# A change to a kernel

A Trainium2 kernel in Tile for eight cores. Each change is traced through the code before it is run; then its result is given, and at the end why.

## The inputs

From the reference program:

~~~python
D_MODEL = 1024
BATCH = 1
SEQ = 2048
DEPTH = 1
GRID_W = 64
HEAD_DIM = 64
ATTN_WIDTH = D_MODEL // 2
N_HEADS = ATTN_WIDTH // HEAD_DIM
N_KV_HEADS = max(1, N_HEADS // 4)
KV_WIDTH = N_KV_HEADS * HEAD_DIM
CONV_CH = D_MODEL - ATTN_WIDTH
CONV_GROUPS = 8
CONV_GROUP_DIM = CONV_CH // CONV_GROUPS
MIX_WIDTH = ATTN_WIDTH + CONV_CH
IN_COLS = ATTN_WIDTH + 2 * KV_WIDTH + 2 * CONV_CH
CONV_WIDTH = 31
FFN_CONV_WIDTH = 3
D_FF = (11 * D_MODEL // 4 + 127) // 128 * 128
ROPE_THETA = 10000.0
ROPE_FREQS = HEAD_DIM // 4
Q_BLOCK = 128
EPS = 1e-6
ALPHA = (2.0 * DEPTH) ** 0.25
BETA = (8.0 * DEPTH) ** -0.25
kernel_name = "hybrid_attn_conformer_convffn_deepnorm_adaln"
_first_inputs = setup_float32
_narrow_inputs = setup_float32
~~~

The reference program's inputs, by name, type and shape, before any split over the cores:

~~~text
x: bfloat16 [1, 2048, 1024]
c: bfloat16 [1, 1024]
w_ada: bfloat16 [1, 1024, 6144]
b_ada: bfloat16 [1, 6144]
w_in: bfloat16 [1, 1024, 1792]
q_norm_g: bfloat16 [1, 64]
k_norm_g: bfloat16 [1, 64]
conv_dw_w: bfloat16 [1, 31, 512]
conv_dw_b: bfloat16 [1, 512]
conv_ln_g: bfloat16 [1, 512]
conv_ln_b: bfloat16 [1, 512]
w_conv_pw2: bfloat16 [1, 512, 512]
attn_out_g: bfloat16 [1, 8, 64]
conv_out_g: bfloat16 [1, 8, 64]
w_o: bfloat16 [1, 1024, 1024]
ln1_g: bfloat16 [1, 1024]
ln1_b: bfloat16 [1, 1024]
w_up: bfloat16 [1, 1024, 5632]
ffn_dw_w: bfloat16 [1, 3, 5632]
ffn_dw_b: bfloat16 [1, 5632]
w_down: bfloat16 [1, 2816, 1024]
ln2_g: bfloat16 [1, 1024]
ln2_b: bfloat16 [1, 1024]
~~~

## The kernel

This version passes the check below. Parts that the changes do not touch are left out, as marked.

~~~python
from contextlib import ExitStack
import numpy as np
import concourse.bass as bass
import concourse.tile as tile
from concourse import libnrt, mybir
f32 = mybir.dt.float32
f32r = mybir.dt.float32r
bf = mybir.dt.bfloat16
AF = mybir.ActivationFunctionType
ALU = mybir.AluOpType
AX = mybir.AxisListType
PSUM = bass.MemoryType.PSUM
# ... lines 13 to 18 left out
def _tables():
    s = 2048
    inv = (10000.0 ** (-np.arange(16, dtype=np.float32) / np.float32(16))).astype(np.float32)
    t = np.arange(s)
    ar = (t // 64).astype(np.float32)[:, None] * inv
    ac = (t % 64).astype(np.float32)[:, None] * inv
    ang = np.concatenate([ar, ar, ac, ac], 1)
    ang = np.concatenate([ang, ang], 1).T
    cs = np.stack([np.cos(ang), np.sin(ang)], 1).astype(np.float32)
    rt = np.zeros((128, 128), np.float32)
    for b in range(0, 128, 32):
        for d in range(16):
            rt[b + 16 + d, b + d] = -1.0
            rt[b + d, b + 16 + d] = 1.0
    bo = np.zeros((128, 128), np.float32)
    bo[:64, :64] = 1 / 64
    bo[64:, 64:] = 1 / 64
    mk = np.ones((8, 128, 2), np.float32)
    mk[0, :, 0] = 0
    mk[7, :, 1] = 0
    id32 = np.tile(np.eye(32, dtype=np.float32), (4, 1))
    neg = np.zeros((128, 2), np.float32)
    neg[64, 0] = neg[0, 1] = -1.0
    consts = np.concatenate([np.eye(128, dtype=np.float32), rt, bo, id32, neg], 1)
    return np.ascontiguousarray(cs), np.ascontiguousarray(consts), mk
def weave(main, side, lo=0, hi=None):
    n = len(main) if hi is None else hi
    done = 0
    for i, step in enumerate(main):
        step()
        want = len(side) if i >= n - 1 else max(0, (i + 1 - lo)) * len(side) // max(1, n - lo)
        while done < want:
            side[done]()
            done += 1
    for k in range(done, len(side)):
        side[k]()
def kernel(tc, ins, outs):
    nc = tc.nc
    out = outs[0]
    PE, DVE, ACT, POOL, SP = nc.tensor, nc.vector, nc.scalar, nc.gpsimd, nc.sync
    pid = nc.partition_id()
    cs_np, const_np, mk_np = _tables()
    cs_d = nc.inline_tensor(cs_np)
    const_d = nc.inline_tensor(const_np)
    mk_d = nc.inline_tensor(mk_np)
    x = ins["x"][0]
    w_in = ins["w_in"][0].rearrange("(k p) n -> p k n", p=128)
    es = ExitStack()
    pool = lambda name, **kw: es.enter_context(tc.tile_pool(name=name, **kw))
    P = pool("pers", bufs=1)
    WU = pool("wup", bufs=3)
    W = pool("work", bufs=2)
    DR = es.enter_context(tc.tile_pool(name="dram", bufs=1, space=bass.MemoryType.DRAM))
    PS = ExitStack()
    ps = PS.enter_context(tc.tile_pool(name="ps1", bufs=1, space=PSUM))
    T = lambda shape, dt, name: P.tile(shape, dt, name=name)
    ring = {"b": ["s0", "s1", "s2"], "m": ["m0", "m1", "m2"], "x": ["x0"], "f": ["m0", "m1", "m2", "x0"], "pv": ["pv"]}
    def pt_(kind, name, shape, dt=f32):
        tag = ring[kind].pop(0)
        ring[kind].append(tag)
        return ps.tile(list(shape), dt, name=name, tag=tag, bufs=1)
    def pb(name, shape=(128, 512), dt=f32):
        return pt_("b", name, shape, dt)
    def px(name, shape=(128, 512), dt=f32):
        return pt_("x", name, shape, dt)
    MAN = ExitStack()
    MAN.enter_context(tc.manual_schedule(engines={mybir.EngineType.PE, mybir.EngineType.DVE, mybir.EngineType.Activation,
                                                  mybir.EngineType.Pool, mybir.EngineType.SP}))
    E1 = ExitStack()
    e1 = E1.enter_context(tc.tile_pool(name="e1", bufs=1, side="right"))
    E0 = ExitStack()
    e0 = E0.enter_context(tc.tile_pool(name="e0", bufs=1, side="right"))
    AT = ExitStack()
    at = AT.enter_context(tc.tile_pool(name="at", bufs=1))
    A_ = lambda shape, dt, name: at.tile(shape, dt, name=name)
    cc_t = T([128, 1], bf, "c_sb")
    SP.dma_start(out=cc_t[:], in_=ins["c"].rearrange("o p -> p o"))
    xo = T([128, 2, 1024], bf, "xo")
    wada = e0.tile([128, 2048], bf, name="wada")
    for t in range(2):
        SP.dma_start(out=xo[:, t, :], in_=x[bass.ds(pid * 256 + t * 128, 128), :])
    SP.dma_start(out=wada[:], in_=ins["w_ada"][0][:, 0:2048])
# ... lines 101 to 120 stand in the diff
    onet = T([128, 1], f32, "onet")
    DVE.memset(onet[:], 1.0)
    nhalf = T([128, 8], f32, "nhalf")
    POOL.memset(nhalf[:], -0.5)
    EG = T([128, 10, 16], bf, "EG")
    POOL.memset(EG[:], 0.0)
    ones512b = T([128, 128], bf, "ones512b")
    DVE.memset(ones512b[:], 1 / 512)
    vown = A_([128, 2, 2, 65], bf, "vown")
    DVE.memset(vown[:, :, :, 64:65], 1.0)
    mpad = A_([128, 2, 4, 65], f32r, "mpad")
    DVE.memset(mpad[:].bitcast(f32), 0.0)
    mB = A_([128, 2, 4], f32r, "mB")
    se = T([128, 1], f32, "se")
    DVE.tensor_scalar(se[:], cc_t[:], -43.0, None, op0=ALU.max)
    ACT.activation(se[:], se[:], AF.Exp, scale=-1.0)
    DVE.tensor_scalar(se[:], se[:], 1.0, None, op0=ALU.add)
    sr = T([128, 1], f32, "sr")
    DVE.reciprocal(sr[:], se[:])
    sc = T([128, 1], f32, "sc")
    DVE.tensor_tensor(sc[:], cc_t[:], sr[:], op=ALU.mult)
    shl = T([128, 2], bf, "shl")
    DVE.tensor_copy(shl[:, 0:1], sc[:])
    DVE.tensor_tensor(shl[:, 1:2], sc[:], shl[:, 0:1], op=ALU.subtract)
    KA = A_([128, 8, 256], f32r, "KA")
    KB = A_([128, 8, 256], f32r, "KB")
    qa = A_([128, 4, 256], f32r, "qa")
# ... lines 148 to 156 stand in the diff
        ve = W.tile([128, 1], f32, name="ve", bufs=3)
        rs = W.tile([128, 1], f32, name="rs", bufs=3)
        DVE.tensor_scalar(ve[0:rows, :], mv[0:rows, 1:2], EPS, None, op0=ALU.add)
        POOL.tensor_tensor(rs[0:rows, :], ve[0:rows, :], nhalf[0:rows, 0:1], op=ALU.pow)
        return mv, rs
    def stats_b(mv, rs, rows=128):
        nb = W.tile([128, 1], f32, name="nb", bufs=3)
        DVE.scalar_tensor_tensor(nb[0:rows, :], mv[0:rows, 0:1], -1.0, rs[0:rows, :], op0=ALU.mult, op1=ALU.mult)
        return nb
    def bn(st, src, h, rows=128):
        DVE.bn_stats(st[0:rows, h, :], src[:, h * 512:h * 512 + 512])
    new_st = lambda: W.tile([128, 2, 6], f32, name="st6", bufs=3)
    mod = T([128, 48], f32, "mod")
    mod1 = T([128, 16], f32, "mod1")
    vec = T([128, nrow1], f32, "vec")
    identb = T([128, 128], bf, "identb")
    def mod_mm(lo, hi, wsrc):
        n = hi - lo
        pm = (pb if lo == 0 else px)("pmod")
        for m in range(n):
            PE.matmul(pm[:, 2 * m:2 * m + 2], lhsT=wsrc[:, m * 128:m * 128 + 128], rhs=shl[:], start=True, stop=True)
        part = T([128, n], f32, f"part{lo}")
        DVE.tensor_reduce(part[:], pm[:, 0:2 * n].rearrange("p (m t) -> p m t", t=2), axis=AX.X, op=ALU.add)
        return part
    def mod_gather(lo, hi, part):
        allp = T([128, 8, hi - lo], f32, f"allp{lo}")
        with tc.collective(replica_groups=G8, shared_outs=[allp[:]], sems=1) as cc:
            cc.remote_dma_broadcast_einops(allp[:], part[:], remote_sem=cc.sems[0], repeat="R p f -> S p R f")
            cc.wait_inc(cc.sems[0], 16, acquire=[allp[:]])
        return allp
    def mod_sum(lo, hi, allp):
        DVE.tensor_reduce(mod[:, lo:hi], allp[:].rearrange("p r m -> p m r"), axis=AX.X, op=ALU.add)
        DVE.tensor_tensor(mod[:, lo:hi], mod[:, lo:hi], vec[:, lo:hi], op=ALU.add)
    xn = e0.tile([128, 2, 1024], f32r, name="xn")
    st0, st1 = new_st(), new_st()
    bn(st0, xo[:, 0, :], 0)
    bn(st0, xo[:, 0, :], 1)
    m0 = stats_a(st0)
    bn(st1, xo[:, 1, :], 0)
    nb0 = stats_b(*m0)
    ACT.activation(xn[:, 0, :], xo[:, 0, :], AF.Identity, bias=nb0[:], scale=m0[1][:])
    bn(st1, xo[:, 1, :], 1)
    m1_ = stats_a(st1)
# ... lines 200 to 246 stand in the diff
    u16 = e1.tile([128, 8, 288], bf, name="u16")
    pqk = pb("pq")
    for i, d in enumerate((0, 4, 1, 5, 2, 6, 3, 7)):
        pt = ptm[d // 2][:, d % 2, :]
        if d < 4:
            ACT.activation(u32[:, d, :], pt, AF.Identity, bias=mod[:, d:d + 1], scale=mod1[:, d:d + 1])
        else:
            DVE.tensor_scalar(u32[:, d, :], pt, mod1[:, d:d + 1], mod[:, d:d + 1], op0=ALU.mult, op1=ALU.add)
        PE.matmul(pqk[:, 0:256], lhsT=wqk[:, d, 512:640], rhs=u32[:, d, :], start=i == 0, stop=i == 7)
# ... lines 256 to 261 stand in the diff
        ACT.activation(sq[:, 0:n], pq[:, 0:n], AF.Square)
        og = off[gname]
        if n == 256:
            DVE.tensor_scalar(qg[:, 0:n], pq[:, 0:n], vec[:, og:og + 1], None, op0=ALU.mult)
# ... lines 266 to 276 stand in the diff
        if last:
            ACT.preload_act_table_set("exp_and_others")
        nt = n // 256
        v3 = lambda ap: ap[:, 0:n].rearrange("p (j t) -> p j t", t=256)
        cosb = cs[:, 0:1, :].to_broadcast([128, nt, 256])
        sinb = cs[:, 1:2, :].to_broadcast([128, nt, 256])
        t1 = qw.tile([128, 512], f32, name="t1", bufs=1)
        t2 = qw.tile([128, 512], f32, name="t2", bufs=1)
        (DVE if n == 256 else POOL).tensor_tensor(v3(t1), v3(qg[:].bitcast(f32)), cosb, op=ALU.mult)
# ... lines 286 to 329 stand in the diff
        DVE.tensor_copy(vown[:, :, :, 0:64], pvv[:])
# ... lines 331 to 339 stand in the diff
        if ch < 3:
            POOL.tensor_copy(wt[:, 0, :, 0:1], VA[:, 0, 0, 0, 0:1].unsqueeze(1).to_broadcast([128, 2, 1]))
        for vg in range(2):
            SP.dma_start(out=wt[:, :, vg, :], in_=wup[:, :, vg * 2816 + ch * 256:vg * 2816 + ch * 256 + 256])
        return wt
    wadb = wqb[:].rearrange("p k n -> p (k n)")
# ... lines 346 to 379 stand in the diff
        js = slice(jp * 2, jp * 2 + 2)
        m4 = W.tile([128, 2, 2, 4], f32, name="m4")
        def step(ji, ch):
            j = jp * 2 + ji
            mxs = [pt_("m", "mx", [128, 512]) for _ in range(2)]
            PE.matmul(mxs[0][:], lhsT=qa[0:64, j, qs],
                      rhs=KA[0:64, ch * 2:ch * 2 + 2, :].rearrange("p r t -> p (r t)"), start=True, stop=True)
            PE.matmul(mxs[1][:], lhsT=qb[64:128, j, qs],
                      rhs=KB[64:128, ch * 2:ch * 2 + 2, :].rearrange("p r t -> p (r t)"), start=True, stop=True)
            for kv in range(2):
                DVE.tensor_reduce(m4[:, ji, kv, ch:ch + 1], mxs[kv][:], axis=AX.X, op=ALU.max)
            if ji == 1 and ch == 3:
                DVE.tensor_reduce(mpad[:, qt, js, 64], m4[:, :, 0, :], axis=AX.X, op=ALU.max)
                DVE.tensor_reduce(mB[:, qt, js], m4[:, :, 1, :], axis=AX.X, op=ALU.max)
        def rows():
            pmx = px("pmx", (128, 4, 128))
            for ji in range(2):
                PE.matmul(pmx[0:65, ji, :], lhsT=mpad[:, qt, jp * 2 + ji, :], rhs=ident, start=True, stop=True)
            for ji in range(2):
                PE.matmul(pmx[0:1, 2 + ji, :], lhsT=mB[:, qt, jp * 2 + ji:jp * 2 + ji + 1], rhs=ident, start=True, stop=True)
# ... lines 400 to 438 stand in the diff
    e2 = E2.enter_context(tc.tile_pool(name="e2", bufs=1, side="right"))
    E3 = ExitStack()
    e3 = E3.enter_context(tc.tile_pool(name="e3", bufs=1, side="right"))
    wpw = e3.tile([128, 4, 512], bf, name="wpw")
    for c in range(2):
        for r in range(2):
            SP.dma_start(out=wpw[64 * c:64 * c + 64, 2 * r:2 * r + 2, :],
                         in_=ins["w_conv_pw2"][0].rearrange("(u c r i) n -> c r i u n", u=2, c=2, r=2)[c, r])
    wo = e2.tile([128, 8, 1024], bf, name="wo")
    wo_d = ins["w_o"][0]
    SP.dma_start(out=wo[:, 4:8, :], in_=wo_d[512:1024, :].rearrange("(k p) n -> p k n", p=128))
    for kv in range(2):
        SP.dma_start(out=wo[kv * 64:kv * 64 + 64, 0:4, :],
                     in_=wo_d[kv * 256:kv * 256 + 256, :].rearrange("(j d) n -> d j n", d=64))
    hc = e3.tile([128, 4, 256], bf, name="hc")
    pc = []
    def conv_begin():
        ring["m"] = ["m0", "m1", "m2"]
        ring["m"].pop()
        pc.append(px("pc0", (128, 2, 256)))
        pc.append(ps.tile([128, 2, 256], f32, name="pc1", tag="m2", bufs=1))
    def conv_end():
        for r in range(2):
            for u in range(2):
                q = 2 * r + u
                o_ = off["conv_dw_b"] + q
                if r:
                    DVE.tensor_scalar(hc[:, q, :], pc[r][:, u, :], vec[:, o_:o_ + 1], None, op0=ALU.add)
                else:
                    ACT.activation(hc[:, q, :], pc[r][:, u, :], AF.Identity, bias=vec[:, o_:o_ + 1])
        ring["m"] = ["m0", "m1", "m2"]
    def taps(u, lo, hi):
        for t in range(lo, hi):
            for c in range(2):
                for r in range(2):
                    PE.matmul(pc[r][64 * c:64 * c + 64, u, :], lhsT=dgw[64 * r:64 * r + 64, 2 * u + c, t, :],
                              rhs=hT[64 * r:64 * r + 64, 2 * u + c, 1 + t:257 + t], start=t == 0, stop=t == 30,
                              tile_position=(64 * r, 64 * c))
    cuts = [0, 4, 8, 12, 16, 20, 24, 28, 31]
    conv = [conv_begin] + [lambda u=u, i=i: taps(u, cuts[i], cuts[i + 1]) for u in range(2) for i in range(8)]
    def gates():
        mod_sum(16, 48, allp1)
        DVE.tensor_scalar(mod1[:, 8:16], mod[:, 32:40], 1.0, None, op0=ALU.add)
        gcol = T([128, 2, 8], f32r, "gcol")
        DVE.tensor_copy(gcol[:, 0, :], mod[:, 16:24])
        DVE.tensor_copy(gcol[:, 1, :], mod[:, 40:48])
        pgt = px("pgt", (16, 128))
        PE.transpose(pgt[:].bitcast(f32r), gcol[:].rearrange("p a b -> p (a b)"), ident)
        grow = T([16, 128], bf, "grow")
        ACT.copy(grow[:], pgt[:])
        gdram = DR.tile([16, 128], bf, name="gdram")
        SP.dma_start(out=gdram[:], in_=grow[:])
        SP.dma_start(out=gate[:].rearrange("p a b -> p (a b)"),
                     in_=gdram[:].rearrange("a b -> (a b)").partition_broadcast(128))
    gate = T([128, 2, 1024], bf, "gate")
    gb = e2.tile([128, 4, 1024], bf, name="gb")
    rows2 = e3.tile([88, 2, 128], bf, name="rows2")
    wd0 = e2.tile([128, 11, 1024], bf, name="wd0")
    wdd = ins["w_down"][0].rearrange("(k p) n -> p k n", p=128)
    def late_loads():
        for i, n in enumerate(("ln1_g", "ln1_b", "ln2_g", "ln2_b")):
            SP.dma_start(out=gb[:, i, :], in_=ins[n][0].partition_broadcast(128))
        SP.dma_start(out=rows2[0:44, 0, :], in_=ins["ffn_dw_b"][0].rearrange("(r p) -> r p", p=128))
        for i, (a, b) in enumerate([(44, 0), (0, 1), (44, 1)]):
            SP.dma_start(out=rows2[a:a + 44, b, :], in_=ins["ffn_dw_w"][0, i, :].rearrange("(r p) -> r p", p=128))
        SP.dma_start(out=wd0[:], in_=wdd[:, 0:11, :])
    def wo_scale(k, h):
        hs_ = slice(h * 512, h * 512 + 512)
        POOL.tensor_tensor(wo[:, k, hs_], wo[:, k, hs_], gate[:, 0, hs_], op=ALU.mult)
    cen = e3.tile([128, 4, 256], bf, name="cen")
    csq = e3.tile([128, 4, 256], bf, name="csq")
    hs = e3.tile([128, 4, 256], bf, name="hs")
    V = {}
    def c_mean():
        V["mu"] = px("pmu")
        for g in range(4):
            PE.matmul(V["mu"][:, 0:256], lhsT=ones512b[:], rhs=hc[:, g, :], start=g == 0, stop=g == 3)
    def c_cen(g):
        DVE.tensor_tensor(cen[:, g, :], hc[:, g, :], V["mu"][:, 0:256], op=ALU.subtract)
        ACT.activation(csq[:, g, :], cen[:, g, :], AF.Square)
    def c_var():
        pva = px("pva", (128, 2))
        for t in range(2):
            for g in range(4):
                PE.matmul(pva[:, t:t + 1], lhsT=csq[:, g, t * 128:t * 128 + 128], rhs=ones512b[:, 0:1], start=g == 0, stop=g == 3)
        va = e3.tile([128, 2], f32, name="va")
        DVE.tensor_scalar(va[:], pva[:], EPS, None, op0=ALU.add)
        V["vr"] = e3.tile([128, 2], f32, name="vr")
        POOL.tensor_tensor(V["vr"][:], va[:], nhalf[:, 0:2], op=ALU.pow)
    def c_bc():
        V["rs"] = prs = px("prs", (128, 256))
        for t in range(2):
            dg = e3.tile([128, 128], bf, name="dgt", bufs=2)
            DVE.tensor_scalar(dg[:], identb[:], V["vr"][:, t:t + 1], None, op0=ALU.mult)
            PE.matmul(prs[:, t * 128:t * 128 + 128], lhsT=onesb[:], rhs=dg[:], start=True, stop=True)
        V["rsb"] = e3.tile([128, 256], bf, name="rsb")
        ACT.copy(V["rsb"][:], prs[:])
    def c_norm(g):
        cn = e3.tile([128, 256], bf, name="cn", bufs=2)
        POOL.tensor_tensor(cn[:], cen[:, g, :], V["rsb"][:], op=ALU.mult)
        hn = e3.tile([128, 256], bf, name="hn", bufs=2)
        og, ob = off["conv_ln_g"] + g, off["conv_ln_b"] + g
        DVE.tensor_scalar(hn[:], cn[:], vec[:, og:og + 1], vec[:, ob:ob + 1], op0=ALU.mult, op1=ALU.add)
        sg = e3.tile([128, 256], f32, name="sgc", bufs=2)
        ACT.activation(sg[:], cn[:], AF.Tanh, scale=vech[:, g:g + 1], bias=vech[:, 4 + g:5 + g])
        V[g] = (hn, sg)
    def c_silu(g):
        hn, sg = V[g]
        DVE.scalar_tensor_tensor(hs[:, g, :], sg[:], 1.0, hn[:], op0=ALU.add, op1=ALU.mult)
    conv_ln = [c_mean] + [lambda g=g: c_cen(g) for g in range(4)] + [c_var, lambda: None, c_bc, lambda: c_norm(0), lambda: c_norm(1),
               lambda: (c_silu(0), c_norm(2)), lambda: (c_silu(1), c_norm(3)), lambda: (c_silu(2), c_silu(3))]
    def pw_a(t):
        V["pw"] = pw = px("ppw")
        for k in range(4):
            PE.matmul(pw[:], lhsT=hs[:, k, t * 128:t * 128 + 128], rhs=wpw[:, k, :], start=k == 0, stop=k == 3)
        V["yw"] = yw = e3.tile([128, 512], f32, name="yw")
        V["sq"] = sq = e3.tile([128, 512], f32, name="sqw")
        ACT.activation(sq[:], pw[:], AF.Square)
        DVE.tensor_copy(yw[:], pw[:])
    def pw_b(t):
        ss = e3.tile([128, 8], f32, name="wss")
        DVE.tensor_reduce(ss[:], V["sq"][:].rearrange("p (g d) -> p g d", d=64), axis=AX.X, op=ALU.add)
        DVE.tensor_scalar(ss[:], ss[:], 1 / 64, 4 * EPS, op0=ALU.mult, op1=ALU.add)
        V["wr"] = wr = e3.tile([128, 8], f32, name="wrr")
        POOL.tensor_tensor(wr[:], ss[:], nhalf[:], op=ALU.pow)
    def pw_c(t):
        V["yn"] = yn = e3.tile([128, 512], bf, name="yn")
        DVE.tensor_tensor(yn[:].rearrange("p (g d) -> p g d", d=64), V["yw"][:].rearrange("p (g d) -> p g d", d=64),
                          V["wr"][:].unsqueeze(2).to_broadcast([128, 8, 64]), op=ALU.mult)
    def pw_d(t):
        ptt = px("pty", (128, 4, 128), bf)
        for g in range(4):
            PE.transpose(ptt[:, g, :], V["yn"][:, g * 128:g * 128 + 128], identb[:])
        for g in range(4):
            og = off["conv_out_g"] + g
            ACT.activation(mixT[:, 4 + g, t * 128:t * 128 + 128], ptt[:, g, :], AF.Copy, scale=vec[:, og:og + 1])
# ... lines 575 to 578 left out
    def attend(qt, jp):
        qs = slice(qt * 128, qt * 128 + 128)
        js = slice(jp * 2, jp * 2 + 2)
        po = pt_("pv", "po", [128, 2, 2, 65], f32)
        pts = {}
        D = {}
        def step(kt):
            if kt < 16:
                pst = pb("pst")
                for kv, (KK, qq) in enumerate(((KA, qa), (KB, qb))):
                    PE.matmul(pst[:, kv * 256:kv * 256 + 256], lhsT=KK[:, kt // 2, (kt % 2) * 128:(kt % 2) * 128 + 128],
                              rhs=qq[:, js, qs], start=True, stop=True)
                pt = W.tile([128, 2, 2, 128], bf, name="pT", tag="pT", bufs=6)
                ACT.activation(pt[:].rearrange("p a b c -> p (a b c)"), pst[:], AF.Exp, scale=0.125)
                pts[kt] = pt
            if kt >= LAG:
                k2 = kt - LAG
                pt = pts.pop(k2)
                for kv in range(2):
                    for ji in range(2):
                        PE.matmul(po[:, kv, ji, :], lhsT=pt[:, kv, ji, :], rhs=VA[:, k2 // 2, k2 % 2, kv, :],
                                  start=(k2 == 0 and kv == 0 and ji == 0), stop=(k2 == 15 and kv == 1 and ji == 1),
                                  skip_group_check=True)
        def fa():
            D["osb"] = osb = W.tile([128, 2, 2, 65], f32, name="osb")
            ACT.copy(osb[:], po[:])
            D["sq"] = sq = W.tile([128, 2, 2, 65], f32, name="osq")
            ACT.activation(sq[:], osb[:], AF.Square)
        def fb():
            sq = D["sq"]
            ss = W.tile([128, 2, 2], f32, name="oss")
            DVE.tensor_reduce(ss[:], sq[:, :, :, 0:64], axis=AX.X, op=ALU.add)
            l2 = W.tile([128, 2, 2], f32, name="ol2")
            DVE.tensor_scalar(l2[:], sq[:, :, :, 64], EPS, None, op0=ALU.mult)
            DVE.scalar_tensor_tensor(ss[:], ss[:], 1 / 64, l2[:], op0=ALU.mult, op1=ALU.add)
            D["rr"] = rr = W.tile([128, 2, 2], f32, name="orr")
            POOL.tensor_tensor(rr[:].rearrange("p a b -> p (a b)"), ss[:].rearrange("p a b -> p (a b)"), nhalf[:, 0:4],
                               op=ALU.pow)
        def fc():
            ot = W.tile([128, 2, 2, 64], bf, name="ot")
            DVE.tensor_tensor(ot[:].rearrange("p j v d -> p v j d"), D["osb"][:, :, :, 0:64],
                              D["rr"][:].unsqueeze(3).to_broadcast([128, 2, 2, 64]), op=ALU.mult)
            ptt = px("ptt", (128, 2, 128), bf)
            for ji in range(2):
                PE.transpose(ptt[:, ji, :], ot[:, ji, :, :].rearrange("p v d -> p (v d)"), identb[:])
            for ji in range(2):
                og = off["attn_out_g"] + jp * 2 + ji
                ACT.activation(mixT[:, jp * 2 + ji, qs], ptt[:, ji, :], AF.Copy, scale=vec[:, og:og + 1])
        return [lambda kt=kt: step(kt) for kt in range(16 + LAG)], [fa, fb, lambda: None, fc]
    x1 = T([128, 2, 1024], bf, "x1")
    u2 = T([128, 8, 258], bf, "u2")
    def res_ln(psum, resid, gi, dst):
# ... lines 631 to 633 left out
        st = new_st()
        H = lambda h: slice(h * 512, h * 512 + 512)
        def half(h):
            DVE.scalar_tensor_tensor(y[:, H(h)], resid[:, H(h)], ALPHA, psum[h][:], op0=ALU.mult, op1=ALU.add)
            DVE.bn_stats(st[:, h, :], y[:, H(h)])
        def stats():
            R["m"] = stats_a(st)
        def norm():
            mv, rs = R["m"]
            nb = stats_b(mv, rs)
            ACT.activation(xb[:, H(0)], y[:, H(0)], AF.Identity, bias=nb[:], scale=rs[:])
            DVE.tensor_scalar(xb[:, H(1)], y[:, H(1)], mv[:, 0:1], rs[:], op0=ALU.subtract, op1=ALU.mult)
        def aff(h):
            DVE.tensor_tensor(xb[:, H(h)], xb[:, H(h)], gb[:, gi, H(h)], op=ALU.mult)
            DVE.tensor_tensor(dst[h][:], xb[:, H(h)], gb[:, gi + 1, H(h)], op=ALU.add)
        return half, stats, norm, aff
    def post(qt):
        qs = slice(qt * 128, qt * 128 + 128)
        pw = [pt_("m", "pwo", [128, 512]) for _ in range(2)]
        half, stats, norm, aff = res_ln(pw, xo[:, qt, :], 0, [x1[:, qt, 0:512], x1[:, qt, 512:1024]])
        R = {}
        def mm(n, ks):
            for k in ks:
                PE.matmul(pw[n][:], lhsT=mixT[:, k, qs], rhs=wo[:, k, n * 512:n * 512 + 512], start=k == 4, stop=k == 3)
        def aff_bn(h):
            aff(h)
            if h == 1:
                R["st"] = new_st()
            bn(R["st"], x1[:, qt, :], h)
        def st2():
            R["m"] = stats_a(R["st"])
        def norm2():
# ... lines 666 to 668 left out
            ACT.activation(x2[:, 0:512], x1[:, qt, 0:512], AF.Identity, bias=nb[:], scale=rs[:])
            DVE.tensor_scalar(x2[:, 512:1024], x1[:, qt, 512:1024], mv[:, 0:1], rs[:], op0=ALU.subtract, op1=ALU.mult)
            R["pt"] = pt_("m", "pu2", [128, 8, 128], bf)
        def tr(ds):
            for d in ds:
                PE.transpose(R["pt"][:, d, :], R["x2"][:, d * 128:d * 128 + 128], identb[:])
            for d in ds:
                dst = u2[:, d, 1 + qt * 128:129 + qt * 128]
                if d % 2:
                    DVE.tensor_scalar(dst, R["pt"][:, d, :], mod1[:, 8 + d:9 + d], mod[:, 24 + d:25 + d], op0=ALU.mult, op1=ALU.add)
                else:
                    ACT.activation(dst, R["pt"][:, d, :], AF.Identity, bias=mod[:, 24 + d:25 + d], scale=mod1[:, 8 + d:9 + d])
# ... lines 681 to 706 left out
    PM.close()
    MAN = ExitStack()
    MAN.enter_context(tc.manual_schedule(engines={mybir.EngineType.PE, mybir.EngineType.DVE, mybir.EngineType.Activation,
                                                  mybir.EngineType.Pool, mybir.EngineType.SP}))
    fv = T([128, 2, 88], f32, "fv")
    pfv = px("pf", (128, 2, 128), bf)
    for i in range(2):
        PE.transpose(pfv[:, i, 0:88], rows2[:, i, :], identb[0:88, 0:88])
# ... lines 715 to 718 left out
    PS.close()
    ed = T([128, 2, 8], bf, "ed")
# ... lines 721 to 726 left out
    DVE.tensor_copy(u2[:, :, 0], EG[:, bass.ds(pid, 1), 8:16].rearrange("p o f -> p (o f)"))
    DVE.tensor_copy(u2[:, :, 257], EG[:, bass.ds(pid + 2, 1), 0:8].rearrange("p o f -> p (o f)"))
    AT.close()
    E3.close()
    F = ExitStack()
    cpool = F.enter_context(tc.tile_pool(name="cp", bufs=1, side="right"))
    fs = F.enter_context(tc.tile_pool(name="fs", bufs=1))
    pf = F.enter_context(tc.tile_pool(name="ps2", bufs=1, space=PSUM))
    wd1 = fs.tile([128, 11, 1024], bf, name="wd1")
    SP.dma_start(out=wd1[:], in_=wdd[:, 11:22, :])
    Cs = [cpool.tile([128, 7, 1024], bf, name=f"C{qt}") for qt in range(2)]
    wds = lambda k: (wd0, wd1)[k // 11][:, k % 11, :]
    for k in range(22):
        POOL.tensor_tensor(wds(k), wds(k), gate[:, 1, :], op=ALU.mult)
    MAN.close()
    act = fs.tile([128, 22, 256], bf, name="act")
    for ch in range(11):
        wt = wts[ch] if ch < 3 else load_wu(ch)
        for s in range(2):
            c = ch * 2 + s
            res = []
            for vg in (1, 0):
                pu = pf.tile([128, 512], f32, name="pu", tag="pu", bufs=4)
                for k in range(8):
                    PE.matmul(pu[:, 0:258], lhsT=wt[:, k, vg, s * 128:s * 128 + 128], rhs=u2[:, k, :], start=k == 0, stop=k == 7)
# ... lines 752 to 754 left out
                ACT.activation(t[:], pu[:, 0:256], AF.Identity, bias=w(-1), scale=w(0))
                t2 = fs.tile([128, 256], f32, name="tc2", tag="tc2", bufs=4)
                DVE.scalar_tensor_tensor(t2[:], pu[:, 1:257], w(1), t[:], op0=ALU.mult, op1=ALU.add)
                t3 = fs.tile([128, 256], bf, name="tc3", tag="tc3", bufs=4)
                DVE.scalar_tensor_tensor(t3[:], pu[:, 2:258], w(2), t2[:], op0=ALU.mult, op1=ALU.add)
# ... lines 760 to 762 left out
            DVE.tensor_tensor(act[:, c, :], ge[:], res[1][:], op=ALU.mult)
            if c >= 8:
                z = c - 8
                DVE.tensor_scalar(Cs[z // 7][:, z % 7, :], act[:, c, 0:1].to_broadcast([128, 1024]), 0.0, None, op0=ALU.mult)
# ... lines 767 to 769 left out
    for qt in range(2):
        pd = []
        for n in range(2):
            pdn = pf.tile([128, 512], f32, name="pd", tag="pd", bufs=4)
            pd.append(pdn)
            for k in range(22):
                PE.matmul(pdn[:], lhsT=act[:, k, qt * 128:qt * 128 + 128], rhs=wds(k)[:, n * 512:n * 512 + 512],
# ... lines 777 to 786 left out
        for h in (1, 0):
            SP.dma_start(out=out4[qt][:, 0, h * 512:h * 512 + 512], in_=zo[h][:])
        for arm in tc.SwitchCoreId([mybir.EngineType.Pool], n=512):
# ... lines 790 to 796 left out
            for h in (1, 0):
                sem = cc.sems[2 * qt + h]
                if r:
                    mask = libnrt.get_dma_mask_from_physical(arm.pa.phys, dst.phys)
                    cc.remote_dma(C[:, r - 1, h * 512:h * 512 + 512], zo[h][:], remote_sem=sem, pid=dst.pnc,
# ... lines 802 to 805 left out
        for h in (1, 0):
            SP.dma_start(out=out4[qt][:, 1:8, h * 512:h * 512 + 512], in_=C[:, :, h * 512:h * 512 + 512])
    CCS.close()
    F.close()
    E2.close()
    es.close()
~~~

## The check

Each version is built for the chip and then run in the instruction-level simulator with its race detector on. The run must end, and the outputs must be finite and agree with the reference within bounds. A version can fail by a data race, a semaphore race, a deadlock, NaN or inf, wrong values, a read of memory that it has not written, or a refusal by the build. The simulator fills memory that was never written with NaN and refuses most reads of bytes that still belong to an earlier tile. Tile gives a tile its slot at its first write; tiles of one tag take their slots in the order in which the code first writes them, while other ready work may be reordered; a deadlock over slots is found when the kernel is built. The race detector takes semaphore waits and drains, with what follows from them, as order. Queue order serves between TensorE's matmuls and transposes, except in the row-tile case below; on another engine it does not order a compute instruction's write after an earlier compute instruction's read, whatever the distance. It also counts as data races, when nothing orders them, two engines on one PSUM bank and 32-partition quadrant, reads included; two matmuls from different row tiles of one tiling mode into one bank and quadrant; and two Pool instructions in which different Q7 cores both read or both write the same 16 partitions, the cores being counted from each operand's start partition. A wait on an engine's compute instruction covers its earlier compute instructions. Most reads of SBUF or PSUM bytes last written under another tensor's name are refused, padding included.

## Change 1, to the kernel above

~~~diff
--- before.py
+++ after.py
@@ -101,20 +101,40 @@
     cf = T([128, 418], f32r, "cf")
     POOL.dma_start(out=cf[:], in_=const_d[:, :])
     ident, rotT, bones, id32 = cf[:, 0:128], cf[:, 128:256], cf[:, 256:384], cf[:, 384:416]
+    rows1 = e1.tile([128, 128], bf, name="rows1")
+    off = {"b_ada": 0, "q_norm_g": 48, "k_norm_g": 49}
+    SP.dma_start(out=rows1[0:48, :], in_=ins["b_ada"][0].rearrange("(r p) -> r p", p=128))
+    xh = e1.tile([32, 1024], bf, name="xh")
+    SP.dma_start(out=xh[0:16, :], in_=x[bass.ds(((pid + 7) % 8) * 256 + 240, 16), :])
+    SP.dma_start(out=xh[16:32, :], in_=x[bass.ds(((pid + 1) % 8) * 256, 16), :])
     wkv = e1.tile([128, 8, 256], bf, name="wkv")
     SP.dma_start(out=wkv[:], in_=w_in[:, :, 512:768])
     wqb = e1.tile([128, 8, 512], bf, name="wqb")
     SP.dma_start(out=wqb[:, 0:4, :], in_=w_in[:, 0:4, 0:512])
-    rows1 = e1.tile([128, 128], bf, name="rows1")
-    off = {"b_ada": 0, "q_norm_g": 48, "k_norm_g": 49}
-    SP.dma_start(out=rows1[0:48, :], in_=ins["b_ada"][0].rearrange("(r p) -> r p", p=128))
     for n in ("q_norm_g", "k_norm_g"):
         for kv in range(2):
-            SP.dma_start(out=rows1[off[n]:off[n] + 1, kv * 64:kv * 64 + 64], in_=ins[n][0:1, :])
-    xh = e1.tile([32, 1024], bf, name="xh")
-    SP.dma_start(out=xh[0:16, :], in_=x[bass.ds(((pid + 7) % 8) * 256 + 240, 16), :])
-    SP.dma_start(out=xh[16:32, :], in_=x[bass.ds(((pid + 1) % 8) * 256, 16), :])
+            ACT.dma_start(out=rows1[off[n]:off[n] + 1, kv * 64:kv * 64 + 64], in_=ins[n][0:1, :])
+    cdw = e1.tile([31, 512], bf, name="cdw")
+    ACT.dma_start(out=cdw[:], in_=ins["conv_dw_w"][0])
+    o = 64
+    for n in ("conv_dw_b", "conv_ln_g", "conv_ln_b"):
+        off[n] = o
+        for r in range(2):
+            (ACT if n == "conv_dw_b" else SP).dma_start(
+                out=rows1[o + 2 * r:o + 2 * r + 2, :].rearrange("u (c i) -> u c i", i=64),
+                in_=ins[n][0].rearrange("(u c r i) -> r u c i", u=2, c=2, r=2)[r])
+        o += 4
+    off["attn_out_g"] = o
+    for kv in range(2):
+        SP.dma_start(out=rows1[o:o + 4, kv * 64:kv * 64 + 64], in_=ins["attn_out_g"][0, kv * 4:kv * 4 + 4, :])
+    o += 4
+    off["conv_out_g"] = o
+    SP.dma_start(out=rows1[o:o + 4, :], in_=ins["conv_out_g"][0].rearrange("(r k) d -> r (k d)", k=2))
     nrow1 = 84
+    mk = T([128, 2], f32, "mk")
+    SP.dma_start(out=mk[:], in_=mk_d[bass.ds(pid, 1), :, :].rearrange("o p f -> (o p) f"))
+    cs = A_([128, 2, 256], f32, "cs")
+    SP.dma_start(out=cs[:], in_=cs_d[:, :, bass.ds(pid * 256, 256)])
     ACT.preload_act_table_set("natural_log_exp_and_others")
     epst = T([128, 1], f32, "epst")
     DVE.memset(epst[:], EPS)
@@ -148,9 +168,6 @@
     qb = A_([128, 4, 256], f32r, "qb")
     POOL.memset(qa[64:128].bitcast(f32), 0.0)
     POOL.memset(qb[0:64].bitcast(f32), 0.0)
-    zb = lambda lo, c: cf[lo:lo + 64, c:c + 1].bitcast(f32).unsqueeze(2).to_broadcast([64, 8, 256])
-    ACT.copy(KA[64:128, :, :], zb(64, 416))
-    ACT.copy(KB[0:64, :, :], zb(0, 417))
     def stats_a(st, rows=128):
         mv = W.tile([128, 2], f32, name="mv", bufs=3)
         DVE.bn_aggr(mv[0:rows, :], st[0:rows, :, :].rearrange("p a b -> p (a b)"))
@@ -200,47 +217,41 @@
     part0 = mod_mm(0, 16, wada)
     nb1 = stats_b(*m1_)
     ACT.activation(xn[:, 1, :], xo[:, 1, :], AF.Identity, bias=nb1[:], scale=m1_[1][:])
+    DVE.tensor_copy(identb[:], ident.bitcast(f32))
+    sth = new_st()
+    bn(sth, xh[:], 0, 32)
+    bn(sth, xh[:], 1, 32)
+    mh, rh = stats_a(sth, 32)
     allp0 = mod_gather(0, 16, part0)
-    DVE.tensor_copy(identb[:], ident.bitcast(f32))
+    zb = lambda lo, c: cf[lo:lo + 64, c:c + 1].bitcast(f32).unsqueeze(2).to_broadcast([64, 8, 256])
+    ACT.copy(KA[64:128, :, :], zb(64, 416))
+    ACT.copy(KB[0:64, :, :], zb(0, 417))
+    ptm = [pt_("f", "ptr", [128, 2, 256]) for _ in range(4)]
+    def x_tr(t):
+        for d in range(8):
+            PE.transpose(ptm[d // 2][:, d % 2, t * 128:128 + t * 128].bitcast(f32r), xn[:, t, d * 128:d * 128 + 128], ident)
+    x_tr(0)
     pv = pb("pvec", (128, 128), bf)
     PE.transpose(pv[:, 0:50], rows1[0:50, :], identb[0:50, 0:50])
-    DVE.tensor_copy(vec[:, 0:50], pv[:, 0:50])
-    ptm = [pt_("f", "ptr", [128, 2, 256]) for _ in range(4)]
-    for t in range(2):
-        for d in range(8):
-            PE.transpose(ptm[d // 2][:, d % 2, t * 128:128 + t * 128].bitcast(f32r), xn[:, t, d * 128:d * 128 + 128], ident)
+    x_tr(1)
+    pv2 = pt_("pv", "pvec2", [128, 5, 128], bf)
+    pv4 = pb("pvec3", (128, 128), bf)
+    PE.transpose(pv4[:, 0:nrow1 - 64], rows1[64:nrow1, :], identb[64:nrow1, 64:nrow1])
+    for g in range(4):
+        PE.transpose(pv2[:, g, 0:31], cdw[:, g * 128:g * 128 + 128], identb[0:31, 0:31])
     wqk = e1.tile([128, 8, 640], f32r, name="wqk")
-    DVE.tensor_copy(wqk[:, :, 512:640], wkv[:, :, 0:128])
     def cast(eng, kh, kv):
-        ks = slice(kh * 4, kh * 4 + 4)
         for k in range(kh * 4, kh * 4 + 4, 2):
             eng.tensor_copy(wqk[:, k:k + 2, 0:512].rearrange("p k (j c) -> p k j c", c=128)[:, :, :, kv * 64:kv * 64 + 64],
                             wqb[:, k:k + 2, kv * 256:kv * 256 + 256].rearrange("p k (j d) -> p k j d", d=64))
-    cast(DVE, 0, 0)
-    cast(DVE, 0, 1)
+    DVE.tensor_copy(vec[:, 0:50], pv[:, 0:50])
+    DVE.tensor_copy(wqk[:, :, 512:640], wkv[:, :, 0:128])
+    cast(POOL, 0, 0)
+    cast(POOL, 0, 1)
     mod_sum(0, 16, allp0)
     DVE.tensor_scalar(mod1[:, 0:8], mod[:, 8:16], 1.0, None, op0=ALU.add)
     DVE.tensor_copy(wqb[:, 4, 0:1], mod[:, 0:1])
     SP.dma_start(out=wqb[:, 4:8, :], in_=w_in[:, 4:8, 0:512])
-    cs = A_([128, 2, 256], f32, "cs")
-    SP.dma_start(out=cs[:], in_=cs_d[:, :, bass.ds(pid * 256, 256)])
-    mk = T([128, 2], f32, "mk")
-    SP.dma_start(out=mk[:], in_=mk_d[bass.ds(pid, 1), :, :].rearrange("o p f -> (o p) f"))
-    o = 64
-    for n in ("conv_dw_b", "conv_ln_g", "conv_ln_b"):
-        off[n] = o
-        for r in range(2):
-            SP.dma_start(out=rows1[o + 2 * r:o + 2 * r + 2, :].rearrange("u (c i) -> u c i", i=64),
-                         in_=ins[n][0].rearrange("(u c r i) -> r u c i", u=2, c=2, r=2)[r])
-        o += 4
-    off["attn_out_g"] = o
-    for kv in range(2):
-        SP.dma_start(out=rows1[o:o + 4, kv * 64:kv * 64 + 64], in_=ins["attn_out_g"][0, kv * 4:kv * 4 + 4, :])
-    o += 4
-    off["conv_out_g"] = o
-    SP.dma_start(out=rows1[o:o + 4, :], in_=ins["conv_out_g"][0].rearrange("(r k) d -> r (k d)", k=2))
-    cdw = e1.tile([31, 512], bf, name="cdw")
-    SP.dma_start(out=cdw[:], in_=ins["conv_dw_w"][0])
     wglu = e1.tile([128, 8, 1024], bf, name="wglu")
     SP.dma_start(out=wglu[:, :, 512:1024], in_=w_in[:, :, 1280:1792])
     u32 = e1.tile([128, 8, 256], f32r, name="u32")
@@ -256,6 +267,9 @@
     E0.close()
     QW = ExitStack()
     qw = QW.enter_context(tc.tile_pool(name="qw", bufs=1, side="right"))
+    xhn = e1.tile([32, 1024], bf, name="xhn")
+    kown = A_([128, 256], f32r, "kown")
+    VA = A_([128, 8, 2, 2, 65], bf, "VA")
     def qk_a(pq, n, gname):
         sq = qw.tile([128, 512], f32r, name="sq", bufs=2)
         qg = qw.tile([128, 512], f32r, name="qg", bufs=2)
@@ -266,11 +280,13 @@
         else:
             ACT.activation(qg[:, 0:n], pq[:, 0:n], AF.Copy, scale=vec[:, og:og + 1])
         return sq, qg
-    def qk_b(sq, qg, n, last=False):
+    def qk_p(sq, qg, n):
         pms = pb("pms")
         PE.matmul(pms[:, 0:n], lhsT=bones, rhs=sq[:, 0:n], start=True, stop=True)
         pr = pb("prot")
         PE.matmul(pr[:, 0:n], lhsT=rotT, rhs=qg[:, 0:n], start=True, stop=True)
+        return qg, pms, pr
+    def qk_b(qg, pms, pr, n, last=False):
         lg = qw.tile([128, 512], f32, name="lg", bufs=1)
         ACT.activation(lg[:, 0:n], pms[:, 0:n], AF.Ln, bias=epst[:])
         ACT.activation(lg[:, 0:n], lg[:, 0:n], AF.Exp, scale=-0.5)
@@ -286,44 +302,75 @@
         DVE.tensor_tensor(v3(t2), v3(pr), sinb, op=ALU.mult)
         DVE.tensor_tensor(t2[:, 0:n], t2[:, 0:n], t1[:, 0:n], op=ALU.add)
         return t2, lg
-    xhn = e1.tile([32, 1024], bf, name="xhn")
-    kown = A_([128, 256], f32r, "kown")
+    def q_mm(pq, jj, ks, js=(0, 1)):
+        for k in ks:
+            for j in js:
+                PE.matmul(pq[:, j * 256:j * 256 + 256], lhsT=wqk[:, k, (jj * 2 + j) * 128:(jj * 2 + j) * 128 + 128],
+                          rhs=u32[:, k, :], start=k == 0 and j == js[0], stop=k == 7, skip_group_check=True)
+    def q_fin(jj, t2, lg):
+        for q, lo in ((qa, 0), (qb, 64)):
+            h = slice(lo, lo + 64)
+            DVE.tensor_tensor(q[h, jj * 2:jj * 2 + 2, :].rearrange("p j t -> p (j t)"), t2[h, :], lg[h, :], op=ALU.mult)
+    hT = A_([128, 4, 288], bf, "hT")
+    ring["g"] = ["x0", "pv", "s0", "s1", "s2"]
+    sgs, pgs, pas = {}, {}, {}
+    def glu_g(g):
+        pgs[g] = pt_("g", "pgg", [128, 512])
+        for k in range(8):
+            c0 = 512 + g * 128
+            PE.matmul(pgs[g][:, 0:288], lhsT=wglu[:, k, c0:c0 + 128], rhs=u16[:, k, :], start=k == 0, stop=k == 7)
+    def glu_t(g):
+        sgs[g] = qw.tile([128, 288], f32, name="sg", bufs=2)
+        ACT.activation(sgs[g][:], pgs[g][:, 0:288], AF.Tanh, scale=0.5)
+    def glu_a(g):
+        pas[g] = pt_("g", "pga", [128, 512])
+        for k in range(8):
+            PE.matmul(pas[g][:, 0:288], lhsT=wglu[:, k, g * 128:g * 128 + 128], rhs=u16[:, k, :], start=k == 0, stop=k == 7)
+    def glu_h(g):
+        DVE.scalar_tensor_tensor(hT[:, g, :], sgs[g][:], 1.0, pas[g][:, 0:288], op0=ALU.add, op1=ALU.mult)
+    for c in range(2):
+        DVE.tensor_copy(u16[:, 4 * c:4 * c + 4, 16:272], u32[:, 4 * c:4 * c + 4, :].bitcast(f32))
+    sq, qg = qk_a(pqk, 256, "k_norm_g")
     cast(POOL, 1, 0)
-    sq, qg = qk_a(pqk, 256, "k_norm_g")
-    t2, lg = qk_b(sq, qg, 256)
+    cast(POOL, 1, 1)
+    pq0 = pt_("f", "pq0", [128, 512])
+    ks_ = qk_p(sq, qg, 256)
+    DVE.tensor_scalar(xhn[:], xh[:], mh[0:32, 0:1], rh[0:32, :], op0=ALU.subtract, op1=ALU.mult)
+    q_mm(pq0, 0, range(4))
+    t2, lg = qk_b(*ks_, 256)
     DVE.tensor_tensor(kown[:], t2[:, 0:256], lg[:, 0:256], op=ALU.mult)
     DVE.tensor_copy(wglu[:, 0, 0:1], kown[:, 0:1])
     SP.dma_start(out=wglu[:, :, 0:256], in_=w_in[:, :, 768:1024])
     SP.dma_start(out=wglu[:, :, 256:512], in_=w_in[:, :, 1024:1280])
-    cast(DVE, 1, 1)
-    VA = A_([128, 8, 2, 2, 65], bf, "VA")
-    def q_proj(jj):
-        pq = pb("pq")
-        for j in range(2):
-            for k in range(8):
-                PE.matmul(pq[:, j * 256:j * 256 + 256], lhsT=wqk[:, k, (jj * 2 + j) * 128:(jj * 2 + j) * 128 + 128],
-                          rhs=u32[:, k, :], start=k == 0, stop=k == 7)
-        return qk_a(pq, 512, "q_norm_g")
-    def q_fin(jj, s):
-        t2, lg = qk_b(*s, 512, jj == 1)
-        for q, lo in ((qa, 0), (qb, 64)):
-            h = slice(lo, lo + 64)
-            DVE.tensor_tensor(q[h, jj * 2:jj * 2 + 2, :].rearrange("p j t -> p (j t)"), t2[h, :], lg[h, :], op=ALU.mult)
+    ph = pb("phalo", (128, 8, 32), bf)
+    for d in range(8):
+        PE.transpose(ph[:, d, :], xhn[:, d * 128:d * 128 + 128], identb[0:32, 0:32])
+    ht = qw.tile([128, 8, 32], bf, name="ht", tag="ht", bufs=1)
+    b3 = lambda ap: ap.unsqueeze(2).to_broadcast([128, 8, 32])
+    DVE.tensor_tensor(ht[:], ph[:], b3(mod1[:, 0:8]), op=ALU.mult)
+    DVE.tensor_tensor(ht[:], ht[:], b3(mod[:, 0:8]), op=ALU.add)
+    DVE.tensor_scalar(u16[:, :, 0:16], ht[:, :, 0:16], mk[:, 0:1], None, op0=ALU.mult)
+    DVE.tensor_scalar(u16[:, :, 272:288], ht[:, :, 16:32], mk[:, 1:2], None, op0=ALU.mult)
+    id64b = T([128, 64], bf, "id64b")
+    DVE.tensor_tensor(id64b[:], identb[:, 0:64], identb[:, 64:128], op=ALU.add)
+    cw = A_([128, 4, 31], bf, "cw")
+    DVE.tensor_scalar(cw[:], pv2[:, 0:4, 0:31], 0.5, None, op0=ALU.mult)
+    DVE.tensor_copy(vec[:, 64:nrow1], pv4[:, 0:nrow1 - 64])
+    vech = T([128, 8], f32, "vech")
+    DVE.tensor_scalar(vech[:], vec[:, off["conv_ln_g"]:off["conv_ln_g"] + 8], 0.5, None, op0=ALU.mult)
+    onesb = T([128, 128], bf, "onesb")
+    DVE.memset(onesb[:], 1.0)
+    dgw = A_([128, 4, 31, 64], bf, "dgw")
+    def dg(g, lo, hi):
+        POOL.tensor_tensor(dgw[:, g, lo:hi], id64b[:].unsqueeze(1).to_broadcast([128, hi - lo, 64]),
+                           cw[:, g, lo:hi].unsqueeze(2).to_broadcast([128, hi - lo, 64]), op=ALU.mult)
     with tc.collective(replica_groups=G8, shared_outs=[KA[0:64, :, :], KB[64:128, :, :], VA[:]], sems=2) as cc:
         cc.remote_dma_broadcast_einops(KA[0:64, :, :], kown[0:64, :], remote_sem=cc.sems[0], repeat="R p f -> S p R f")
         cc.remote_dma_broadcast_einops(KB[64:128, :, :], kown[64:128, :], remote_sem=cc.sems[0],
                                        repeat="R p f -> S p R f")
-        s0 = q_proj(0)
-        for c in range(4):
-            DVE.tensor_copy(u16[:, 2 * c:2 * c + 2, 16:272], u32[:, 2 * c:2 * c + 2, :].bitcast(f32))
-        sth = new_st()
-        bn(sth, xh[:], 0, 32)
-        bn(sth, xh[:], 1, 32)
-        mh, rh = stats_a(sth, 32)
-        s1 = q_proj(1)
-        q_fin(0, s0)
-        DVE.tensor_scalar(xhn[:], xh[:], mh[0:32, 0:1], rh[0:32, :], op0=ALU.subtract, op1=ALU.mult)
-        pvv = pt_("pv", "pvv", [128, 2, 2, 64], f32)
+        q_mm(pq0, 0, range(4, 8))
+        sq0, qg0 = qk_a(pq0, 512, "q_norm_g")
+        pvv = pt_("b", "pvv", [128, 2, 2, 64])
         for t in range(2):
             for k in range(8):
                 PE.matmul(pvv[:, t], lhsT=u16[:, k, 16 + t * 128:144 + t * 128], rhs=wkv[:, k, 128:256], start=k == 0, stop=k == 7)
@@ -331,9 +378,23 @@
         cc.remote_dma_broadcast_einops(VA[:].rearrange("p r a b c -> p r (a b c)"),
                                        vown[:].rearrange("p a b c -> p (a b c)"),
                                        remote_sem=cc.sems[1], repeat="R p f -> S p R f")
-        q_fin(1, s1)
+        pq1 = pt_("f", "pq1", [128, 512])
+        q_mm(pq1, 1, range(8), (0,))
+        p0 = qk_p(sq0, qg0, 512)
+        q_mm(pq1, 1, range(8), (1,))
+        t2, lg = qk_b(*p0, 512)
+        q_fin(0, t2, lg)
+        glu_g(0)
+        sq1, qg1 = qk_a(pq1, 512, "q_norm_g")
+        p1 = qk_p(sq1, qg1, 512)
+        t2, lg = qk_b(*p1, 512, True)
+        glu_t(0)
+        glu_g(1)
+        glu_t(1)
+        dg(0, 0, 16)
         cc.wait_inc(cc.sems[0], 32, acquire=[KA[0:64, :, :], KB[64:128, :, :]])
         cc.wait_inc(cc.sems[1], 16, acquire=[VA[:]])
+    fin1 = lambda: q_fin(1, t2, lg)
     wup = ins["w_up"][0].rearrange("(k p) n -> p k n", p=128)
     def load_wu(ch):
         wt = WU.tile([128, 8, 2, 256], bf, name="wu", tag="wu", bufs=3)
@@ -346,34 +407,9 @@
     POOL.tensor_copy(wadb[:, 0:1], VA[:, 0, 0, 0, 0:1])
     SP.dma_start(out=wadb, in_=ins["w_ada"][0][:, 2048:6144])
     wts = [load_wu(ch) for ch in range(3)]
-    MAN.close()
-    ph = pt_("pv", "phalo", [128, 8, 32], bf)
-    for d in range(8):
-        PE.transpose(ph[:, d, :], xhn[:, d * 128:d * 128 + 128], identb[0:32, 0:32])
-    ht = qw.tile([128, 8, 32], bf, name="ht", tag="ht", bufs=1)
-    b3 = lambda ap: ap.unsqueeze(2).to_broadcast([128, 8, 32])
-    DVE.tensor_tensor(ht[:], ph[:], b3(mod1[:, 0:8]), op=ALU.mult)
-    DVE.tensor_tensor(ht[:], ht[:], b3(mod[:, 0:8]), op=ALU.add)
-    DVE.tensor_scalar(u16[:, :, 0:16], ht[:, :, 0:16], mk[:, 0:1], None, op0=ALU.mult)
-    DVE.tensor_scalar(u16[:, :, 272:288], ht[:, :, 16:32], mk[:, 1:2], None, op0=ALU.mult)
-    pv = pt_("pv", "pvec2", [128, 5, 128], bf)
-    pv4 = px("pvec3", (128, 128), bf)
-    PE.transpose(pv4[:, 0:nrow1 - 64], rows1[64:nrow1, :], identb[64:nrow1, 64:nrow1])
-    for g in range(4):
-        PE.transpose(pv[:, g, 0:31], cdw[:, g * 128:g * 128 + 128], identb[0:31, 0:31])
-    DVE.tensor_copy(vec[:, 64:nrow1], pv4[:, 0:nrow1 - 64])
-    cw = A_([128, 4, 31], bf, "cw")
-    DVE.tensor_scalar(cw[:], pv[:, 0:4, 0:31], 0.5, None, op0=ALU.mult)
-    vech = T([128, 8], f32, "vech")
-    DVE.tensor_scalar(vech[:], vec[:, off["conv_ln_g"]:off["conv_ln_g"] + 8], 0.5, None, op0=ALU.mult)
-    id64b = T([128, 64], bf, "id64b")
-    DVE.tensor_tensor(id64b[:], identb[:, 0:64], identb[:, 64:128], op=ALU.add)
-    onesb = T([128, 128], bf, "onesb")
-    POOL.memset(onesb[:], 1.0)
-    dgw = A_([128, 4, 31, 64], bf, "dgw")
-    for g in range(4):
-        POOL.tensor_tensor(dgw[:, g], id64b[:].unsqueeze(1).to_broadcast([128, 31, 64]),
-                           cw[:, g, :].unsqueeze(2).to_broadcast([128, 31, 64]), op=ALU.mult)
+    dg(0, 16, 31)
+    for g in range(1, 4):
+        dg(g, 0, 31)
     mixT = T([128, 8, 256], bf, "mixT")
     def smax(qt, jp):
         qs = slice(qt * 128, qt * 128 + 128)
@@ -400,39 +436,36 @@
             ACT.copy(qa[64:65, js, qs], pmx[64:65, 0:2, :])
             ACT.copy(qb[0:1, js, qs], pmx[0:1, 2:4, :])
         return [lambda a=a, b=b: step(a, b) for a in range(2) for b in range(4)], rows
-    hT = A_([128, 4, 288], bf, "hT")
-    glu = []
-    sgs = {}
-    def glu_g(g):
-        pg_ = pb("pgg")
-        for k in range(8):
-            c0 = 512 + g * 128
-            PE.matmul(pg_[:, 0:288], lhsT=wglu[:, k, c0:c0 + 128], rhs=u16[:, k, :], start=k == 0, stop=k == 7)
-        sg = qw.tile([128, 288], f32, name="sg", bufs=2)
-        ACT.activation(sg[:], pg_[:, 0:288], AF.Tanh, scale=0.5)
-        sgs[g] = sg
-    pas = {}
-    def glu_a(g):
-        pas[g] = pb("pga")
-        for k in range(8):
-            PE.matmul(pas[g][:, 0:288], lhsT=wglu[:, k, g * 128:g * 128 + 128], rhs=u16[:, k, :], start=k == 0, stop=k == 7)
-    def glu_h(g):
-        DVE.scalar_tensor_tensor(hT[:, g, :], sgs[g][:], 1.0, pas[g][:, 0:288], op0=ALU.add, op1=ALU.mult)
-    glu = [lambda: glu_g(0), lambda: glu_a(0), lambda: glu_g(1), lambda: (glu_h(0), glu_a(1)), lambda: glu_g(2),
-           lambda: (glu_h(1), glu_a(2)), lambda: glu_g(3), lambda: (glu_h(2), glu_a(3))]
     S0, R0 = smax(0, 0)
     S1, R1 = smax(0, 1)
     S2, R2 = smax(1, 0)
     S3, R3 = smax(1, 1)
-    glu[0]()
     S0[0]()
-    for i in range(1, 8):
-        S0[i]()
-        glu[i]()
+    glu_a(0)
+    S0[1]()
+    fin1()
+    glu_h(0)
+    glu_g(2)
+    S0[2]()
+    glu_t(2)
+    glu_a(1)
+    S0[3]()
+    glu_h(1)
+    glu_g(3)
+    S0[4]()
+    glu_t(3)
+    glu_a(2)
+    S0[5]()
+    glu_h(2)
+    glu_a(3)
+    S0[6]()
+    S0[7]()
+    ring["b"] = ["s0", "s1", "s2"]
     part1 = mod_mm(16, 48, wadb)
     allp1 = mod_gather(16, 48, part1)
     R0()
     glu_h(3)
+    MAN.close()
     QW.close()
     E1.close()
     E2 = ExitStack()
~~~

### Trace

1. Hunks in order.
 - Loads: `rows1`, `xh`, `cdw`, `mk`, `cs` are loaded earlier, some through `ACT.dma_start`.
 - The `zb` fills of `KA[64:128]` and `KB[0:64]` move down after `mod_gather`.
 - Prologue: halo statistics move up. `x_tr` splits the transposes, `pv2` takes tag `pv`, `pv4` takes a `"b"` tag, and casts go to Pool.
 - `xhn`, `kown`, `VA` are declared earlier.
 - `qk_b` splits into `qk_p` (PE, two `"b"` banks) and `qk_b`.
 - `q_mm` replaces `q_proj`, with `pq0`/`pq1` in ring `"f"`. Ring `"g"` is new. Halo, `cw`, `vec[:, 64:84]` and `dgw` work moves before the collective.
 - The first `MAN.close()` moves from before the halo to after `glu_h(3)`, and the smax/GLU interleave is rewritten.

2. Loads. `rows1[0:48]`, rows 48 and 49, and rows 64 to 83 are all written by DMAs in the new block. `o` runs 64, 68, 72, 76, 80, and the last load fills 80:84, which agrees with `nrow1 = 84`. Rows 50 to 63 remain unwritten, but `rows1[0:50, :]` and `rows1[64:nrow1, :]` skip them. `cdw` is [31, 512], read as `cdw[:, g * 128:...]` for g = 0..3, ending at 512. These close.

3. The `zb` fills. Does anything read the zeroed halves earlier? The first readers are the attention matmuls over `KA`/`KB`, and the max matmuls use only `KA[0:64]` and `KB[64:128]`. The broadcasts write the opposite halves. The later place still precedes all readers.

4. Halo statistics: `sth` has three rotating slots and uses 32 rows of `xh`. `nhalf[0:rows, 0:1]` was set by memset. `xhn` is written by DVE before the `ph` transposes. Closed by definition order.

5. PSUM tags by hand. Ring `"b"` starts `["s0","s1","s2"]`, and every tag has one buffer.
 - `mod_mm(0, 16, wada)` calls `pb`: `pmod` gets s0.
 - The four `ptm` tiles come from `"f"`: m0, m1, m2, x0.
 - `pv = pb("pvec", ...)`: s1.
 - `pv2` is on tag pv.
 - `pv4 = pb("pvec3", ...)`: s2.
 - `pqk = pb("pq")`: s0. `pmod` was reduced into `part0` before, so s0 is free.
 - `pq0 = pt_("f", ...)`: m0. `ptm[0]` is consumed by d = 0 and d = 1 in the `u32` loop, so it is free.
 - `qk_p(sq, qg, 256)`: `pms = pb("pms")` gets s1, and `pr = pb("prot")` gets s2.

6. Question: are s1 and s2 free when `qk_p` writes them? s1 held `pvec`, whose reader `DVE.tensor_copy(vec[:, 0:50], pv[:, 0:50])` stands before `mod_sum(0, 16, allp0)`, ahead of `qk_p`; free. s2 holds `pvec3`, written by `PE.transpose(pv4[:, 0:nrow1 - 64], ...)`. Its only reader is `DVE.tensor_copy(vec[:, 64:nrow1], pv4[:, 0:nrow1 - 64])`, which stands after the halo block, after `cw`, far below `qk_p`. So `PE.matmul(pr[:, 0:n], lhsT=rotT, ...)` must wait for that DVE copy before it may take the slot.

7. Can the DVE copy run first? The section is under `tc.manual_schedule` with PE and DVE among its engines, and the `MAN.close()` that ends it comes only after `glu_h(3)`. DVE therefore keeps the code's order. Between `qk_p` and the copy DVE meets: the `xhn` scalar op, then in `qk_b` `DVE.tensor_tensor(v3(t2), v3(pr), sinb, op=ALU.mult)`, then `kown`, `ht`, `u16`, `id64b`, `cw`, and only then the `vec` copy. The op on `v3(pr)` needs the rotation matmul's result.

8. The wait chain: PE's `pr` matmul waits for the release of `pvec3` in s2; that release waits for DVE's `vec[:, 64:nrow1]` copy; DVE cannot reach it before `t2 = pr * sinb`; that op waits for PE's `pr` matmul. It is a cycle. PE is also in code order, so the `ph` transposes, which `ht` needs, stand behind the `pr` matmul as well. The Trainium skill, on the engines, calls the VectorE queue strict FIFO and allows TensorE only to pull weight loads ahead, so neither queue escapes it.

9. Check of the count against the version before: there `pvec3` used `px` (x0) after the first `MAN.close()`, and the `"b"` order was `pmod` s0, `pvec` s1, `pq` s2, `pms` s0, `prot` s1, with `pvec` copied beforehand. The extra `pb` for `pvec3` shifts the ring by one and puts `prot` on a live tile. Slot order within tag s2 is the code's order, `pvec3` then `prot`, and with one buffer no other slot is available.

10. Remaining places, briefly. `q_mm(pq0, 0, range(4))` starts only at k = 0, j = 0; j = 1 finds cleared bits and overwrites, and the second call for k = 4..7 never starts. For `pq1` the `js=(1,)` call starts again at k = 0 and clears the bank's bits, but the j = 0 sum is finished; as the Trainium skill's PSUM page states, only bits are cleared, not data. Sound.

11. Ring `"g"`: `glu_g(0)` x0, `glu_g(1)` pv, `glu_a(0)` s0, `glu_g(2)` s1, `glu_a(1)` s2, `glu_g(3)` x0, `glu_a(2)` pv, `glu_a(3)` s0. Each predecessor's reader stands earlier: for instance `glu_t(0)` before `glu_g(3)`, `glu_t(1)` before `glu_a(2)`, and `glu_h(0)` before `glu_a(3)`. `sg` has two buffers, and `glu_t(2)` follows `glu_h(0)`. No second cycle here.

12. Pool casts read and write SBUF only (`wqb`, `wqk`), legal. `dg` reads `cw` and `id64b` after their DVE writes, and its ranges 0:16 and 16:31 cover all 31 taps.

13. Weighing: the only fault found is the cycle over slot s2 between `pvec3` and `prot`. It does not depend on timing, since both engines are held to code order, and it comes before any output value can be judged. The forecast is a deadlock, expected while the kernel is built.

Verdict before the run: it deadlocks (chance of passing: 4 in 100).

### Result

The version deadlocked.

~~~text
concourse.bass_interp.DeadlockException: Deadlock detected!
Tile prot_348 (needed by I-349, InstMatmult from kernel.py::287) is waiting for a slot of tag 's2' of pool 'ps1' (bufs=1); all of that tag's slots are held by pvec3_288.
If the tiles on a line above must be live at the same time, raise bufs= for their tag or give some of them another tag.
Core 0, ins I-351, InstMatmult from kernel.py::308 deadlocked waiting for instruction I-349, InstMatmult from kernel.py::287 to start in instruction I-351
Core 0, ins I-352, InstMatmult from kernel.py::308 deadlocked waiting for instruction I-351, InstMatmult from kernel.py::308 to start in instruction I-352
Core 0, ins I-353, InstMatmult from kernel.py::308 deadlocked waiting for instruction I-351, InstMatmult from kernel.py::308 to start in instruction I-353
Core 0, ins I-356, InstMatmult from kernel.py::308 deadlocked waiting for instruction I-354, InstMatmult from kernels/tile_own_a
~~~

## Trying a fix

Steps 6 to 8 found this: prot_348, needed by I-349 at line 287, wants tag 's2' while pvec3_288 holds it. The line-308 entries for I-351 to I-353 follow from I-349; the last line is cut. The repair must read pvec3 on DVE ahead of the product on prot.

~~~diff
--- before.py
+++ after.py
@@ -246,4 +246,5 @@
                             wqb[:, k:k + 2, kv * 256:kv * 256 + 256].rearrange("p k (j d) -> p k j d", d=64))
     DVE.tensor_copy(vec[:, 0:50], pv[:, 0:50])
+    DVE.tensor_copy(vec[:, 64:nrow1], pv4[:, 0:nrow1 - 64])
     DVE.tensor_copy(wqk[:, :, 512:640], wkv[:, :, 0:128])
     cast(POOL, 0, 0)
@@ -356,5 +357,4 @@
     cw = A_([128, 4, 31], bf, "cw")
     DVE.tensor_scalar(cw[:], pv2[:, 0:4, 0:31], 0.5, None, op0=ALU.mult)
-    DVE.tensor_copy(vec[:, 64:nrow1], pv4[:, 0:nrow1 - 64])
     vech = T([128, 8], f32, "vech")
     DVE.tensor_scalar(vech[:], vec[:, off["conv_ln_g"]:off["conv_ln_g"] + 8], 0.5, None, op0=ALU.mult)
~~~

The moved copy needs only the pvec3 transpose, which PE meets before pq, pms and prot, so s2 is released without anything that follows it. All other reuses in rings b, f and g have their readers earlier in code order, and no tile is added, so space is unchanged. The risk is a fault that the early deadlock hid, such as a race in the longer manual section or wrong values; none shows in the printed lines. Chance of passing: 80 in 100.

The patched version passed the check.

The pass confirms that releasing s2 before `prot` removes the deadlock; the patched version was not run on a chip. The patch cures the fault and keeps the tags and the early halo work. DVE now waits for the `pvec3` transpose before the `wqk` copy from `wkv` and before `mod_sum`. By the code, the copy could also stand just above `sq, qg = qk_a(pqk, 256, "k_norm_g")`; that was not run. The earlier read is not the only possible repair, although the text before the patch says that the repair must be one: the message also offers another tag, which was not tried.

## Why change 1 failed

The deciding rule comes from the check: tiles of one tag take the slot in the order of their first writes in the code, so on a single-buffer tag a later tile waits for the last reader of the earlier one. That reader must not depend on the later tile, either directly or through an engine kept in code order.

Before the change `pvec3` was on x0, a tag that no `prot` takes.

On a chip. The build stops while the instructions are being ordered, so no program exists and nothing reaches a chip.

The trace in hindsight. The forecast of a deadlock was right. Steps 5 to 8 decided it, and they hold.

Two descriptions are wrong, though neither bears on the verdict. Step 1 says that the `dgw` work moves before the collective; only the definition of `dg` stands there, `dg(0, 0, 16)` runs inside the `with tc.collective` block, and the other `dg` calls come after it. Step 3 calls the filled halves of `KA` and `KB` zeroed; `neg` puts -1.0 in row 64 of `KA` and row 0 of `KB`, and only the other rows are zero.

Step 7 infers code order from `tc.manual_schedule`, whose body is not printed; the message, in which one PE matmul waits for an earlier one to start, supports it for PE. The pass of the patched version shows that the places closed in steps 10 and 11, `pq1` and ring `"g"`, fail no check.

To carry over. When a change draws one more tile from a rotating list of single-buffer PSUM tags, recount the tags up to each later tile, and check that the former holder's last reader does not wait for the new tile's first write, either through data or through an engine kept in code order. The same check is due when a change moves that reader later.
